# A change to a kernel

A Trainium2 kernel in Tile. Each change is traced through the code before it is run; then its result is given, and at the end why.

## The inputs

From the reference program:

~~~python
D_MODEL = 2048
BATCH = 1
SEQ = 256
DEPTH = 1
GRID_W = 64
CTX_LEN = 256
EPS = 1e-6
MLA_HEADS = 8
MLA_NOPE = 128
MLA_ROPE = 64
MLA_V = 128
MLA_Q_RANK = 512
MLA_KV_RANK = 512
MLA_SCALE = (MLA_NOPE + MLA_ROPE) ** -0.5
ROPE_BASE = 10000.0
NA_HEADS = 4
NA_HEAD_DIM = 128
NA_KH = 8
NA_KW = 16
NA_SCALE = NA_HEAD_DIM ** -0.5
FN_GROUPS = 4
FN_CH = 128
MLA_WIDTH = MLA_HEADS * MLA_V
NA_WIDTH = NA_HEADS * NA_HEAD_DIM
FN_WIDTH = FN_GROUPS * FN_CH
MIX_WIDTH = MLA_WIDTH + NA_WIDTH + FN_WIDTH
IN_SPLITS = (MLA_Q_RANK, MLA_KV_RANK, MLA_ROPE, NA_WIDTH, NA_WIDTH, NA_WIDTH, FN_WIDTH)
IN_COLS = sum(IN_SPLITS)
D_FF = 5632
CONV_W = 3
Q_BLOCK = 128
HEAD_DIM = 64
A_Q_HEADS = 16
A_KV_HEADS = 4
A_GROUP = A_Q_HEADS // A_KV_HEADS
WINDOW = 128
B_HEADS = 16
BLOCK = 128
D_FF_2 = ((8 * D_MODEL // 3 + 255) // 256) * 256
A_Q_W = A_Q_HEADS * HEAD_DIM
A_KV_W = A_KV_HEADS * HEAD_DIM
B_W = B_HEADS * HEAD_DIM
IN_WIDTH = sum(IN_SPLITS_2)
_drawn_inputs = setup_inputs
def setup_inputs(seed=0):
    out = dict(first_inputs(seed))
    for name, value in second_inputs(seed + 1).items():
        if name != "x":
            out[name + "_2"] = value
    return out
def setup_inputs(seed=0):
    import zlib
    import numpy as np
    out = dict(_drawn_inputs(seed))
    spreads = {}
    factors = {'g_attn': 7.577,
     'g_ffn': 3.292,
     'g_q': 8.0,
     'g_kv': 8.0,
     'na_rpb': 8.0,
     'conv_b': 4.058,
     'norm_mix_g_2': 5.144,
     'sink_logits_2': 17.777,
     'norm_ffn_g_2': 4.065,
     'norm_final_g_2': 7.653}
    for name, (base, spread) in spreads.items():
        noise = np.random.default_rng([zlib.crc32(name.encode()), seed]).standard_normal(out[name].shape)
        drawn = base * np.exp(spread * noise) if base else spread * noise
        out[name] = __import__('jax').numpy.asarray(drawn.astype(out[name].dtype))
    for name, factor in factors.items():
        out[name] = (out[name] * factor).astype(out[name].dtype)
    return out
~~~

## The kernel

This version passes the check below. Parts that the changes do not touch are left out, as marked.

~~~python
import numpy as np
import concourse.bass as bass
import concourse.tile as tile
from concourse import mybir
F32 = mybir.dt.float32
F32R = mybir.dt.float32r
AF = mybir.ActivationFunctionType
ALU = mybir.AluOpType
AX = mybir.AxisListType
PSUM = bass.MemoryType.PSUM
P = 128
T = 256
D = 2048
KD = D // P
EPS = 1e-6
NA_SCALE = 128 ** -0.5
MLA_SCALE = 192 ** -0.5
NEG = -1.0e30
HPAIRS = [(0, 4), (1, 5), (2, 6), (3, 7), (8, 12), (9, 13), (10, 14), (11, 15)]
C_ID, C_ONE, C_SEL = 0, 128, 256
C_PERS = 258
C_COS, C_SIN, C_ROT = 258, 514, 770
C_NA = 898
C_DFC, C_DFL, C_DSL = 962, 1218, 1730
# ... lines 25 to 27 left out
C_END = 3138
V_B = 0
V_GATTN, V_GFFN, V_GFIN, V_NMIX, V_NFFN, V_NFIN = 96, 112, 128, 144, 160, 176
V_GQ, V_GKV = 192, 196
V_CB = 200
V_CW = 288
V_END = 552
NMAN = 14
NWIN = 3
NX = 5
class Stream:
# ... lines 39 to 52 left out
        self.raw = {}
# ... lines 54 to 63 left out
        self.held = 0
        self.ready = {}
    @staticmethod
    def ring_of(tag):
        return "win" if tag == "win1" else "raw"
    def pump_dma(self):
        while self.u_dma < len(self.units) and (self.prev[self.u_dma] is None or self.free[self.prev[self.u_dma]]):
            u = self.u_dma
            tag, ap, n, cuts = self.units[u]
            ring = self.ring_of(tag)
            t = self.rawp[ring].tile([P, 1024 if ring == "win" else 2048], F32, tag=ring, name=f"raw{u}", bufs=self.nraw[ring])
            self.nc.sync.dma_start(t[:, :n], ap)
            self.raw[u] = t
            self.u_dma += 1
    def release(self, u):
        self.free[u] = True
        del self.raw[u]
        self.pos += 1
        self.pump_dma()
    def pump(self):
        self.pump_dma()
        while self.pos < len(self.ops):
# ... lines 86 to 89 left out
            if kind == "split":
                if self.s_split >= self.s_take + self.la:
                    break
                hi = self.hip.tile([P, 1024], F32R, tag="hi", name=f"hi{self.s_split}")
                lo = self.lop.tile([P, 1024], F32R, tag="lo", name=f"lo{self.s_split}")
# ... lines 95 to 99 left out
                if last:
                    self.release(u)
                else:
                    self.pos += 1
            elif kind == "auto":
                self.auto(raw)
                self.release(u)
            else:
                break
    def take(self, tag, n=1):
        self.unhold()
        self.held = n - 1
        s = self.s_take
        assert self.subtag[s] == tag, (tag, self.subtag[s])
        self.s_take += 1
        self.pump()
        if n == 1:
            return self.ready.pop(s)
        return [self.ready.pop(s + i) for i in range(n)]
    def unhold(self):
        self.s_take += self.held
        self.held = 0
        self.pump()
    def take_raw(self, tag):
        self.pump()
        kind, u, a, b, last = self.ops[self.pos]
        assert kind == tag, (kind, tag)
        return self.raw[u]
    def done_raw(self):
        self.release(self.ops[self.pos][1])
        self.pump()
def plan(a):
    units = []
    def add(tag, ap, cuts):
        units.append((tag, ap, cuts[-1] if cuts else ap.shape[-1], cuts))
    H2 = (0, 1024, 2048)
    HQ = (0, 768, 1408)
    mods = [a["wmt"][i] for i in range(64)]
    def mod(n, tag="auto"):
        for _ in range(n):
            units.append((tag, mods.pop(0), 2048, None))
    for kt in range(KD):
        add("wma", a["wma"][kt, 0], None)
# ... lines 143 to 146 left out
    add("kr", a["wkr"], H2)
    mod(1)
    for tag, n, m in (("f", 4, 1), ("qn", 4, 1), ("kn", 4, 4), ("vn", 4, 4)):
        for i in range(n):
            add(tag, a["w" + tag][i], H2)
            if m == 4:
                mod(2)
            elif i % 2:
                mod(1)
    for i in range(3):
        add("uq", a["wuq"][i], H2)
        mod(2 if i else 1)
    for i in range(4):
        add("ukv", a["wukv"][i], H2)
        mod(2 if i < 2 else 1)
    mod(NMAN, "man")
    for i in range(16):
        add("out", a["wout"][i], H2)
        if i % 2 and i < 12:
            mod(1)
    def f1(p):
        add("up", a["wup"][2 * p], H2)
        add("up", a["wup"][2 * p + 1], H2)
    def d1(q):
        for ct in range(16):
            add("down", a["wdown"][q, ct], HQ)
    for i in range(22):
        f1(i)
        if mods and i > 5:
            mod(1)
    assert not mods
    for q in range(4):
# ... lines 179 to 189 left out
    def f2(p):
        add("fin", a["wfin"][2 * p], H2)
        add("fin", a["wfin"][2 * p + 1], H2)
    def d2(q):
        for ct in range(16):
            add("fdn", a["wfdn"][q, ct], HQ)
# ... lines 196 to 202 left out
def emit(tc, nc, a, dump=lambda name, t: None):
    V, S, PE = nc.vector, nc.scalar, nc.tensor
    open_pools = []
    def pool(name, bufs=1, side="left", space=None):
        kw = dict(name=name, bufs=bufs, reuse_waits="tile")
        if space is not None:
            kw["space"] = space
        else:
            kw["side"] = side
        cm = tc.tile_pool(**kw)
        p = cm.__enter__()
        open_pools.append(cm)
        p_cm[id(p)] = cm
        return p
    p_cm = {}
    def close(p):
        cm = p_cm.pop(id(p))
        open_pools.remove(cm)
        cm.__exit__(None, None, None)
    def mm(out, l, r, start, stop, **kw):
        PE.matmul(out, l, r, start=start, stop=stop, **kw)
    def mm3(out, wh, wl, xh, xl, first, last, **kw):
        PE.matmul(out, wh, xh, start=first, stop=False, **kw)
        PE.matmul(out, wh, xl, start=False, stop=False, **kw)
        PE.matmul(out, wl, xh, start=False, stop=last, **kw)
    cpool = pool("const")
    wraw = pool("wraw", 4)
# ... lines 230 to 232 left out
    def bg(n=1):
        while n > 0 and bgq:
            try:
                next(bgq[0])
                n -= 1
            except StopIteration:
                bgq.pop(0)
    def bg_all():
        while bgq:
            bg(1)
    def pipe(tasks, lag=(0, 2, 3)):
        n = len(tasks)
        for tick in range(n + lag[-1]):
            for j in reversed(range(len(lag))):
                t = tick - lag[j]
                if 0 <= t < n:
                    tasks[t][j]()
            yield
    cst = cpool.tile([P, C_PERS], F32, name="cst")
    nc.gpsimd.dma_start(cst, a["cst"][:, 0:C_PERS])
# ... lines 253 to 255 left out
    vec = cpool.tile([P, V_END], F32, name="vec")
    nc.gpsimd.dma_start(vec, a["vec"])
    sinks = cpool.tile([P, 16], F32, name="sinks")
    nc.gpsimd.dma_start(sinks, a["sinks"].partition_broadcast(P))
    modc = cpool.tile([P, 64], F32, name="modc")
    small = pool("small", 4)
    keep = pool("keep")
    K8 = keep.tile([P, 8, T], F32R, name="K8")
    def rsqrt_tok(acc, ntt, psp, pstag, name):
        pm = psp.tile([P, 512], F32, tag=pstag, name=f"pm_{name}")
        for t in range(ntt):
            mm(pm[:, t:t + 1], acc[:, t * P:(t + 1) * P], ones[:, 0:1], True, True)
        return pm
    def rsqrt_of(src, n, inv_dim, y):
        m = small.tile([P, 4], F32, tag="rs_m", name="rs_m")
        s = small.tile([P, 4], F32, tag="rs_s", name="rs_s")
        t = small.tile([P, 4], F32, tag="rs_t", name="rs_t")
        m, s, t = m[:, :n], s[:, :n], t[:, :n]
        V.tensor_scalar(m, src, inv_dim, EPS, op0=ALU.mult, op1=ALU.add)
        S.activation(s, m, AF.Sqrt)
        V.reciprocal(y, s)
        V.tensor_tensor(t, y, y, ALU.mult)
        V.tensor_tensor(t, t, m, ALU.mult)
        V.tensor_scalar(t, t, -0.5, 1.5, op0=ALU.mult, op1=ALU.add)
        V.tensor_tensor(y, y, t, ALU.mult)
    def diag_tok(y, ntt):
        dgs = []
        for t in range(ntt):
            dg = small.tile([P, P], F32, tag="rs_d", name="rs_d", bufs=2)
            V.tensor_scalar(dg, ident, y[:, t:t + 1], None, op0=ALU.mult)
            dgs.append(dg)
        return dgs
    def bcast_diag(dgs, pb):
        for t, dg in enumerate(dgs):
            mm(pb[:, t * P:(t + 1) * P], ones, dg, True, True)
    def bcast_tok(y, ntt, psp, pstag, name):
        pb = psp.tile([P, 512], F32, tag=pstag, name=f"pb_{name}")
        for t in range(0, ntt, 2):
            bcast_diag(diag_tok(y[:, t:t + 2], 2), pb[:, t * P:])
        return pb[:, :ntt * P]
    def norm_rows(acc, rb, psp, pstag, wp):
        ps = psp.tile([P, 512], F32, tag=pstag, name="ps_nr")[:, 0:T]
        mm(ps, ones, acc, True, True)
        m = wp.tile([P, T], F32, tag="nr_m", name="nr_m", bufs=1)
        t = wp.tile([P, T], F32, tag="nr_t", name="nr_t", bufs=1)
        V.tensor_scalar(m, ps, 1.0 / D, EPS, op0=ALU.mult, op1=ALU.add)
        S.activation(rb, m, AF.Abs_reciprocal_sqrt)
        V.tensor_tensor(t, rb, m, ALU.mult)
        V.scalar_tensor_tensor(t, t, -0.5, rb, op0=ALU.mult, op1=ALU.mult)
        V.scalar_tensor_tensor(rb, t, 1.5, rb, op0=ALU.add, op1=ALU.mult)
    nmod = [0]
    def mod_mac(raw):
        i = nmod[0]
        nmod[0] += 1
        V.tensor_tensor_reduce(raw, raw, sb, 1.0, 0.0, ALU.mult, ALU.add, modc[:, i:i + 1])
    def mod_step():
        mod_mac(ws.take_raw("man"))
        ws.done_raw()
    sbp = pool("sbp", side="right")
    sb = sbp.tile([P, D], F32, name="sb")
    hp = pool("hp")
    Hh = hp.tile([P, KD, 512], F32R, name="Hh")
    Hl = hp.tile([P, KD, 512], F32R, name="Hl")
    xp = pool("xp", side="right")
    xc = xp.tile([P, KD, 512], F32, name="xc")
    s1 = pool("s1", 2, side="right")
    ws = Stream(nc, plan(a), {"raw": wraw, "win": s1}, whi, wlo, {"raw": 4, "win": NWIN}, 3, lambda raw: mod_mac(raw))
    cvt = s1.tile([P, KD, 2], F32, name="cvt", bufs=1)
    nc.sync.dma_start(cvt, a["cvt"])
    s32 = s1.tile([P, KD, 32], F32, name="s32", bufs=1)
# ... lines 326 to 333 left out
    pcq = [psA.tile([P, 2, 256], F32, tag=f"cq{i}", name=f"pcq{i}") for i in range(2)]
    pckv = [psA.tile([P, 512], F32, tag=f"ck{i}", name=f"pck{i}") for i in range(4)]
    def g1a_q(k):
        hi, lo = wk[0] = ws.take("win1")
        for j in range(4):
            o = pcq[j // 2][:, j % 2]
            for n, (l, r) in enumerate(((hi, Hh), (hi, Hl), (lo, Hh))):
                mm(o, l[:, j * P:(j + 1) * P], r[:, k, 0:T], k == 0 and j % 2 == 0 and n == 0,
                   k == KD - 1 and n == 2, skip_group_check=True)
    def g1a_kv(k, js=range(4)):
        hi, lo = wk[0]
        for j in js:
            mm3(pckv[j], hi[:, 512 + j * P:640 + j * P], lo[:, 512 + j * P:640 + j * P], Hh[:, k], Hl[:, k],
                k == 0, k == KD - 1)
    wk = [None]
    def gemv(kt, half, gps):
        raw = ws.take_raw("wma")
        for kk8 in range(8):
            kk = half * 8 + kk8
            c = kk % 4
            mm(gps[32 * c:32 * c + 32, :], s32[:, kk, :], raw[:, kk8 * 256:(kk8 + 1) * 256],
               kk < 4, kk >= 12, tile_position=(0, 32 * c))
        ws.done_raw()
    def gemv_out(gps):
        gsb = s1.tile([P, 256], F32, tag="gsb", name="gsb")
        V.tensor_copy(gsb, gps)
        return gsb
    def gemv_bank():
        return psG.tile([P, 256], F32, tag="g", name="gps")
    accx = s1.tile([P, 512], F32, name="accx", bufs=1)
    for k in range(KD):
        if k == 0:
            S.activation(accx, xc[:, 0], AF.Square)
        else:
            sq = s1.tile([P, 512], F32, tag="h", name="sq")
# ... lines 369 to 374 left out
    yx = small.tile([P, 4], F32, name="yx", bufs=1)
    pm = rsqrt_tok(accx, 4, psS, "s", "x")
    rsqrt_of(pm[:, 0:4], 4, 1.0 / D, yx)
    rxb = s1.tile([P, 512], F32, name="rxb", bufs=1)
    S.copy(rxb, bcast_tok(yx, 4, psS, "s", "x"))
    b1 = s1.tile([P, 16], F32, name="b1", bufs=1)
    V.tensor_scalar(b1, vec[:, V_B + 16:V_B + 32], 1.0, None, op0=ALU.add)
    for kt in range(KD):
# ... lines 383 to 393 left out
        sps = psS.tile([P, 512], F32, tag="s", name="sps")
        mm(sps[:, 0:2], gsb[:, 0:128], sel, True, True)
        mm(sps[:, 2:4], gsb[:, 128:256], sel, True, True)
        ab = s1.tile([P, 4], F32, tag="ab", name="ab")
# ... lines 398 to 400 left out
        t = s1.tile([P, 512], F32, tag="h", name="xr")
# ... lines 402 to 418 left out
    kr = s2a.tile([P, 512], F32, name="kr")
    qn = s2a.tile([P, 4, T], F32, name="qn")
    kn = s2a.tile([P, 4, 512], F32, name="kn")
    vn = s2a.tile([P, 4, 512], F32, name="vn")
    rqb = s2a.tile([P, T], F32, name="rqb")
    rkb = s2a.tile([P, 512], F32, name="rkb")
    rkt = s2a.tile([P, 8], F32, name="rkt")
    s2b = pool("s2b", side="right")
    cqh, cql = K8[:, 0:4], K8[:, 4:8]
    ckh = s2b.tile([P, 4, 512], F32R, name="ckh")
    ckl = s2b.tile([P, 4, 512], F32R, name="ckl")
    s2f = pool("s2f", side="right")
    fT = s2f.tile([P, 4, T], F32, name="fT")
    rope = s2f.tile([P, 640], F32, name="rope")
# ... lines 433 to 435 left out
    accq = s2w.tile([P, T], F32, name="accq")
    acck = s2w.tile([P, 512], F32, name="acck")
    lat = [x for k in range(4) for x in ((pcq[k // 2][:, k % 2], cqh[:, k], cql[:, k], accq, V_GQ + k, T, k),
                                         (pckv[k], ckh[:, k], ckl[:, k], acck, V_GKV + k, 512, k))]
    for src, h, l, acc, v0, n, k in lat:
        g = vec[:, v0:v0 + 1]
        S.activation(h, src, AF.Identity, scale=g)
        V.scalar_tensor_tensor(l, src, g, h.bitcast(F32), op0=ALU.mult, op1=ALU.subtract)
    for src, h, l, acc, v0, n, k in lat:
        if k == 0:
            S.activation(acc, src, AF.Square)
        else:
            sq = s2w.tile([P, 512], F32, tag="sq", name="sq2", bufs=2)
# ... lines 449 to 456 left out
    def latent_norms():
        pm = pss.tile([P, 512], F32, tag="s", name="pmq")
# ... lines 459 to 463 left out
        rsqrt_of(pm[:, 4:6], 2, 1.0 / 512, rkt[:, 4:6])
        yield
        d = diag_tok(rkt[:, 0:2], 2)
        yield
        pb = pss.tile([P, 512], F32, tag="s", name="pb_q")
        bcast_diag(d, pb)
        S.mul(rqb, pb[:, 0:T], MLA_SCALE)
        d = diag_tok(rkt[:, 2:4], 2)
        yield
        pb = pss.tile([P, 512], F32, tag="s", name="pb_k")
        bcast_diag(d, pb)
        d = diag_tok(rkt[:, 4:6], 2)
        yield
        bcast_diag(d, pb[:, T:])
        S.copy(rkb, pb)
        yield
    bgq.append(latent_norms())
    def unit_T(ps, tag, xh, xl, nk=16, cuts=(8, 16), n1=T, hook=0):
        k = 0
        for c in cuts:
            hi, lo = ws.take(tag)
            base = k
            while k < c:
                j = k - base
                h, l = (xh[k], xl[k]) if isinstance(xh, list) else (xh[:, k, 0:n1], xl[:, k, 0:n1])
                mm3(ps, hi[:, j * P:(j + 1) * P], lo[:, j * P:(j + 1) * P], h, l, k == 0, k == nk - 1)
                k += 1
            bg(hook)
    def gbank(name):
        return psg.tile([P, 512], F32, tag="g", name=name)
    ps = gbank("ps_kr")
    unit_T(ps, "kr", Hh, Hl, n1=512)
    S.copy(kr, ps)
    bg()
    for i in range(4):
# ... lines 499 to 502 left out
        if i % 2:
            S.copy(fT[:, i - 1:i + 1], ps.rearrange("p (a t) -> p a t", a=2))
    for i in range(4):
        if i % 2 == 0:
# ... lines 507 to 511 left out
    for i in range(4):
        ps = gbank("ps_kn")
        unit_T(ps, "kn", Hh, Hl, n1=512)
        S.copy(kn[:, i], ps)
    pv = [pss.tile([P, 512], F32, tag="s", name=f"pv{t}") for t in range(3)]
    pv.append(pso.tile([P, 512], F32, tag="o", name="pv3"))
    for i in range(4):
        for c in range(2):
            hi, lo = ws.take("vn")
            for kk in range(2):
                k = 4 * i + 2 * c + kk
                for t in range(4):
                    for n, (l, r) in enumerate(((Hh, hi), (Hh, lo), (Hl, hi))):
                        mm(pv[t], l[:, k, t * P:(t + 1) * P], r[:, kk * 512:(kk + 1) * 512], k == 0 and n == 0,
                           k == 15 and n == 2)
    for t in range(4):
        if t % 2:
            S.copy(vn[:, t], pv[t])
        else:
            V.tensor_copy(vn[:, t], pv[t])
    bg_all()
# ... lines 533 to 541 left out
    qno = s3o.tile([P, 8, T], F32, name="qno")
    qro = s3o.tile([P, 4, T], F32, name="qro")
    kno = s3o.tile([P, 8, 512], F32, name="kno")
    kro = s3o.tile([P, 512], F32, name="kro")
    vm = s3o.tile([P, 4, 1024], F32, name="vm")
    bm = s3o.tile([P, 2, 4, 256], F32, name="bm")
    nc.gpsimd.dma_start(bm, a["nab"])
    mna = s3o.tile([P, 64], F32, name="mna")
# ... lines 550 to 554 left out
    def split_out(ps_ap, h, l, eng_hi=None):
        S.copy(h, ps_ap)
        V.tensor_tensor(l, ps_ap, h.bitcast(F32), ALU.subtract)
    fp = pool("fp", 2)
    dft = fp.tile([P, 1280], F32, name="dft", bufs=1)
    nc.gpsimd.dma_start(dft, a["cst"][:, C_DFC:C_DFC + 1280])
    wfn = fp.tile([P, 4, P], F32, name="wfn", bufs=1)
# ... lines 562 to 565 left out
    def rotate(src, dst, psp, tag):
        pr = psp.tile([P, 512], F32, tag=tag, name="pr")
        mm(pr[:, 0:T], rotm, src, True, True)
        t1 = fp.tile([P, T], F32, tag="rt", name="rt")
        V.tensor_tensor(t1, pr[:, 0:T], sinb, ALU.mult)
        V.tensor_tensor(dst, src, cosb, ALU.mult)
        V.tensor_tensor(dst, dst, t1, ALU.add)
    def fourier(g):
        st = {}
        def a0():
            pa = pss.tile([P, 2, 256], F32, tag="s", name="pfa")
            for t in range(2):
                mm(pa[:, t], fT[:, g, t * P:(t + 1) * P], dfc, True, True)
            sA = fp.tile([P, 2, 256], F32, tag="fa", name="fa")
            S.copy(sA, pa)
            st["a"] = sA
        def a1():
            sA = st["a"]
            pb = pss.tile([P, 512], F32, tag="s", name="pfb")
            for t in range(2):
                mm(pb[:, 0:T], sA[:, t, 0:128], dfl[:, t], t == 0, False)
                mm(pb[:, 0:T], sA[:, t, 128:256], dsl[:, t], False, t == 1)
            sB = fp.tile([P, T], F32, tag="fb", name="fb")
            V.tensor_copy(sB, pb[:, 0:T])
            st["b"] = sB
        def a2():
            pc = pso.tile([P, 512], F32, tag="o", name="pfc")
            mm(pc[:, 0:T], wfn[:, g], st["b"], True, True)
            split_out(pc[:, 0:T], K8[:, g], K8[:, 4 + g])
        return [a0, a1, a2]
    def krope():
        rotate(kr[:, 0:T], kro[:, 0:T], pso, "o")
        S.copy(kro[:, T:512], kr[:, T:512])
        yield
    bgq.append(krope())
    def bc2(x, n=2):
        return x.unsqueeze(1).to_broadcast([P, n, x.shape[-1]])
    def gate2(ps):
        return ps.rearrange("p (a t) -> p a t", a=2)
# ... lines 605 to 620 left out
    def qrope():
        for j in range(4):
            src = fp.tile([P, T], F32, tag="rsrc", name="rsrc")
            S.copy(src, qro[:, j])
            rotate(src, qro[:, j], pso, "o")
            yield
    bgq.append(qrope())
    bgq.append(pipe([fourier(g) for g in range(4)], (0, 1, 2)))
# ... lines 629 to 643 left out
    onh = opn.tile([P, 4, T], F32R, name="onh")
    onl = opn.tile([P, 4, T], F32R, name="onl")
# ... lines 646 to 648 left out
    def softmax_task(score, bias, mac, vsrc, h, oh, ol, qb, st):
        def f0():
            ps = pss.tile([P, 512], F32, tag="s", name="ps_s")
# ... lines 652 to 654 left out
            nm = small.tile([P, 1], F32, tag="nm", name="nm")
            V.reduce_max(nm, ps, axis=AX.X, negate=True)
            pr = s4.tile([P, 512], F32, tag="p", name="p")
            sm = small.tile([P, 1], F32, tag="sm", name="sm")
# ... lines 659 to 661 left out
            rs = small.tile([P, 1], F32, tag="rsm", name="rsm")
# ... lines 663 to 665 left out
        def f1():
            pt = psg.tile([P, 4, P], F32, tag="g", name="ps_t")
            for k in range(4):
                PE.transpose(pt[:, k], st["p", qb][:, k * P:(k + 1) * P], ident)
            if qb == 0:
                st["pt"] = s4.tile([P, 4, T], F32, tag="pt", name="pt", bufs=2)
            S.copy(st["pt"][:, :, qb * P:(qb + 1) * P], pt)
        def f2():
            if qb == 0:
                return
            o = pso.tile([P, 512], F32, tag="o", name="ps_o")
            for k in range(4):
                mm(o[:, 0:T], vsrc[:, k, h * P:(h + 1) * P], st["pt"][:, k], k == 0, k == 3)
            split_out(o[:, 0:T], oh, ol)
# ... lines 680 to 684 left out
            def score(ps, h=h, qb=qb):
                mm(ps, qn[:, h, qb * P:(qb + 1) * P], kn[:, h], True, True)
# ... lines 687 to 690 left out
            def score(ps, h=h, qb=qb):
                o = 64 * (h % 2)
                mm(ps, qno[:, h, qb * P:(qb + 1) * P], kno[:, h], True, False)
                mm(ps, qro[o:o + 64, h // 2, qb * P:(qb + 1) * P], kro[o:o + 64], False, True)
# ... lines 695 to 716 left out
    X = xres.tile([P, KD, T], F32, name="X")
    for q in range(4):
        nc.gpsimd.dma_start(X[:, 4 * q:4 * q + 4], a["xc"][q][:, :, 0:T])
    acc1 = xres.tile([P, T], F32, name="acc1")
    acc2 = xres.tile([P, T], F32, name="acc2")
    rb = xres.tile([P, T], F32, name="rb")
    rtok = xres.tile([P, 8], F32, name="rtok")
    gt1 = xres.tile([P, 16], F32, name="gt1")
    A2 = xres.tile([P, 16], F32, name="A2")
    B2 = xres.tile([P, 16], F32, name="B2")
    gt2 = xres.tile([P, 16], F32, name="gt2")
# ... lines 728 to 730 left out
    HXh = hx.tile([P, KD, T + 2], F32R, name="HXh")
    HXl = hx.tile([P, KD, T + 2], F32R, name="HXl")
# ... lines 733 to 736 left out
    def accum_sq(acc, src, first, wp, scale=None):
        if first:
            S.activation(acc, src, AF.Square, **({} if scale is None else {"scale": scale}))
        else:
            sq = wp.tile([P, T], F32, tag="sq", name="sq5")
            S.activation(sq, src, AF.Square, **({} if scale is None else {"scale": scale}))
            V.tensor_tensor(acc, acc, sq, ALU.add)
    first = [psg.tile([P, 512], F32, tag="g", name="ps_out") for _ in range(2)]
    for half in range(2):
        for ct in range(4):
            hi, lo = ws.take("out")
            o = first[ct // 2][:, (ct % 2) * T:(ct % 2 + 1) * T]
            for j in range(8):
                k = 8 * half + j
                for n, (w, x) in enumerate(((hi, 0), (hi, 1), (lo, 0))):
                    mm(o, w[:, j * P:(j + 1) * P], o16[x][k], half == 0 and ct % 2 == 0 and j == 0 and n == 0,
                       half == 1 and j == 7 and n == 2, skip_group_check=True)
    for ct in range(16):
        if ct < 4:
            ps = first[ct // 2]
        else:
            if ct % 2 == 0:
                ps = psg.tile([P, 512], F32, tag="g", name="ps_out")
            unit_T(ps[:, (ct % 2) * T:(ct % 2 + 1) * T], "out", o16[0], o16[1])
        for c in (ct - 1, ct) if ct % 2 else ():
            V.scalar_tensor_tensor(X[:, c], ps[:, (c % 2) * T:(c % 2 + 1) * T], gt1[:, c:c + 1], X[:, c],
                                   op0=ALU.mult, op1=ALU.add)
            g = A2[:, c:c + 1]
            S.activation(HXh[:, c, 0:T], X[:, c], AF.Identity, scale=g)
            V.scalar_tensor_tensor(HXl[:, c, 0:T], X[:, c], g, HXh[:, c, 0:T].bitcast(F32), op0=ALU.mult, op1=ALU.subtract)
            accum_sq(acc1, X[:, c], c == 0, w5)
        if ct == 11:
            V.tensor_tensor(B2, modc[:, 32:48], vec[:, V_B + 48:V_B + 64], ALU.add)
            b2 = B2.unsqueeze(2).to_broadcast([P, KD, 2])
            S.copy(HXh[:, :, T:T + 2], b2)
            V.tensor_tensor(HXl[:, :, T:T + 2], b2, HXh[:, :, T:T + 2].bitcast(F32), ALU.subtract)
    dump("X1", X)
    close(w5)
# ... lines 775 to 777 left out
    def norm_tok(acc, y):
        pm = rsqrt_tok(acc, 2, pss, "s", "n")
        rsqrt_of(pm[:, 0:2], 2, 1.0 / D, y)
    hp2 = pool("hp2", side="right")
    Hh = hp2.tile([P, KD, T], F32R, name="Hh2")
    Hl = hp2.tile([P, KD, T], F32R, name="Hl2")
    ap0 = pool("actp0", side="right")
    w6 = pool("w6", 2, side="right")
    def make_h():
        norm_rows(acc1, rb, pss, "s", w6)
        yield
        ht = {}
        for k in range(KD + 1):
            if k < KD:
                ht[k] = w6.tile([P, T], F32, tag="ht", name="ht")
                V.scalar_tensor_tensor(ht[k], X[:, k], A2[:, k:k + 1], rb, op0=ALU.mult, op1=ALU.mult)
                S.activation(Hh[:, k], ht[k], AF.Identity, bias=B2[:, k:k + 1])
            if k:
                j = k - 1
                V.scalar_tensor_tensor(Hl[:, j], ht[j], B2[:, j:j + 1], Hh[:, j].bitcast(F32), op0=ALU.add, op1=ALU.subtract)
            yield
    acts = {}
    aps = [ap0]
    def act_tiles(q):
        if q not in acts:
            pl = aps[q % 2]
            ah = pl.tile([P, 11, T], F32R, tag="ah", name=f"ah{q}")
            al = pl.tile([P, 11, T], F32R, tag="al", name=f"al{q}")
            acts[q] = (ah, al)
        return acts[q]
    def ffn1_pair(p):
        q, j = divmod(p, 11)
        ah, al = act_tiles(q)
        u = w6.tile([P, 2, T], F32, tag="u", name="u")
        if p < NX:
            v = w6.tile([P, 2, T], F32, tag="v", name="v", bufs=1)
            cc = small.tile([P, 2], F32, tag="cc", name="cc", bufs=2)
            pp = (pss, pso, psg)[p % 3]
            ps = [pp.tile([P, 512], F32, tag="sog"[p % 3], name="ps_up0") for i in range(2)]
            for i in range(2):
                unit_T(ps[i][:, 0:T + 2], "up", HXh, HXl, n1=T + 2, hook=1)
            for i in range(2):
                V.tensor_tensor(v[:, i], ps[i][:, 0:T], rb, ALU.mult)
                S.copy(cc[:, i:i + 1], ps[i][:, T:T + 1])
                S.activation(v[:, i], v[:, i], AF.Identity, bias=cc[:, i:i + 1])
            ps = v
        else:
            ps = psg.tile([P, 2, T], F32, tag="g", name="ps_up")
            for i in range(2):
                unit_T(ps[:, i], "up", Hh, Hl)
        for i in range(2):
            col = 44 * i + p
            cw = [vec[:, V_CW + 88 * r + col:V_CW + 88 * r + col + 1] for r in range(3)]
            S.activation(u[:, i], ps[:, i], AF.Identity, bias=vec[:, V_CB + col:V_CB + col + 1], scale=cw[1])
            V.scalar_tensor_tensor(u[:, i, 1:T], ps[:, i, 0:T - 1], cw[0], u[:, i, 1:T], op0=ALU.mult, op1=ALU.add)
            V.scalar_tensor_tensor(u[:, i, 0:T - 1], ps[:, i, 1:T], cw[2], u[:, i, 0:T - 1], op0=ALU.mult, op1=ALU.add)
        sg = w6.tile([P, T], F32, tag="sg", name="sg")
        S.activation(sg, u[:, 0], AF.Silu)
        t = w6.tile([P, T], F32, tag="ht", name="at")
        V.tensor_tensor(t, sg, u[:, 1], ALU.mult)
        S.copy(ah[:, j], t)
        V.tensor_tensor(al[:, j], t, ah[:, j].bitcast(F32), ALU.subtract)
    def down1(q, last_fn):
        ah, al = act_tiles(q)
        for ct in range(16):
            if ct % 2 == 0:
                ps = psg.tile([P, 2, T], F32, tag="g", name="ps_dn")
            unit_T(ps[:, ct % 2], "down", ah, al, nk=11, cuts=(6, 11))
            for c in (ct - 1, ct) if ct % 2 else ():
                V.scalar_tensor_tensor(X[:, c], ps[:, c % 2], gt2[:, c:c + 1], X[:, c], op0=ALU.mult, op1=ALU.add)
                if last_fn:
                    last_fn(c)
    gg = xres.tile([P, 16], F32, name="gg")
    V.tensor_tensor(gg, vec[:, V_GFIN:V_GFIN + 16], vec[:, V_NMIX:V_NMIX + 16], ALU.mult)
    def finish1(ct):
        accum_sq(acc1, X[:, ct], ct == 0, w6)
        accum_sq(acc2, X[:, ct], ct == 0, w6, scale=vec[:, V_GFIN + ct:V_GFIN + ct + 1])
        g = gg[:, ct:ct + 1]
        S.activation(Hh[:, ct], X[:, ct], AF.Identity, scale=g)
        V.scalar_tensor_tensor(Hl[:, ct], X[:, ct], g, Hh[:, ct].bitcast(F32), op0=ALU.mult, op1=ALU.subtract)
    bgq.append(make_h())
    for p in range(22):
        ffn1_pair(p)
        if p == NX - 1:
            bg_all()
            close(hx)
            aps.append(pool("actp1"))
    V.tensor_tensor(gt2, modc[:, 48:64], vec[:, V_B + 80:V_B + 96], ALU.add)
    for q in range(4):
        down1(q, finish1 if q == 3 else None)
        for p in range(11 * (q + 2), min(11 * (q + 3), 44)):
            ffn1_pair(p)
    dump("X2", X)
    close(w6)
# ... lines 872 to 874 left out
    def norms2():
# ... lines 876 to 882 left out
        d = diag_tok(rtok[:, 2:4], 2)
        yield
        pb = pso.tile([P, 512], F32, tag="o", name="pb_n2")
        bcast_diag(d, pb)
        S.copy(rb, pb[:, 0:T])
        d = diag_tok(rtok[:, 0:2], 2)
        yield
        pb = pso.tile([P, 512], F32, tag="o", name="pb_n1")
        bcast_diag(d, pb)
        S.copy(r1b, pb[:, 0:T])
        yield
    bgq.append(norms2())
    bq = pool("bq", side="right")
    qb_ = bq.tile([P, 8, T], F32, name="qb")
    kb_ = bq.tile([P, 8, T], F32, name="kb")
    vb_ = bq.tile([P, 2, 1024], F32, name="vb")
    oap = pool("oap", side="right")
    oah = K8
    oal = oap.tile([P, 8, T], F32R, name="oal")
# ... lines 902 to 909 left out
    gap = c8.tile([P, 16, T], F32, name="ga")
    w8 = pool("w8", 2)
    aq = pool("aq")
    qa_ = aq.tile([P, 8, T], F32, name="qa")
    ka_ = sb[:, 1024:1536].rearrange("p (c t) -> p c t", t=T)
    va_ = sb[:, 1536:2048].rearrange("p (c t) -> p c t", t=T)
    def resid2():
        for ct in range(16):
            V.scalar_tensor_tensor(X[:, ct], X[:, ct], vec[:, V_GFIN + ct:V_GFIN + ct + 1], r1b, op0=ALU.mult, op1=ALU.mult)
            if ct % 4 == 3:
                yield
    def proj_T(tag, n, dst, scale=None):
        for i in range(n):
            if i % 2 == 0:
                ps = psg.tile([P, 512], F32, tag="g", name="ps_" + tag)
            unit_T(ps[:, (i % 2) * T:(i % 2 + 1) * T], tag, Hh, Hl)
            bg(1)
            if i % 2:
                if scale is None:
                    V.tensor_tensor(dst[:, i - 1:i + 1], gate2(ps), bc2(rb), ALU.mult)
                else:
                    V.scalar_tensor_tensor(dst[:, i - 1:i + 1], gate2(ps), scale, bc2(rb), op0=ALU.mult, op1=ALU.mult)
    def proj_N(tag, ncol, nu, dst, c0):
        nk = 16 // nu
        if ncol == 512:
            pn = [psg.tile([P, 512], F32, tag="g", name="ps_" + tag) for t in range(2)]
        else:
            one = psg.tile([P, 512], F32, tag="g", name="ps_" + tag)
# ... lines 938 to 951 left out
    def win_task(j, half, st):
# ... lines 953 to 957 left out
        def f0():
            ps = pss.tile([P, 512], F32, tag="s", name="ps_w")
# ... lines 960 to 962 left out
            s = w8.tile([P, 384], F32, tag="e0", name="sw")
            V.scalar_tensor_tensor(s, d3, slope, ps[:, 0:384], op0=ALU.mult, op1=ALU.add)
            m = small.tile([P, 2], F32, tag="wm", name="wm")
# ... lines 966 to 968 left out
            sm = small.tile([P, 2], F32, tag="wsm", name="wsm")
            S.activation(s[:, 0:128], s[:, 0:128], AF.Exp, bias=m[:, 0:1], accum_out=sm[:, 0:1])
            S.activation(s[:, 128:384], s[:, 128:384], AF.Exp, bias=m[:, 1:2], accum_out=sm[:, 1:2])
            es = small.tile([P, 2], F32, tag="wes", name="wes")
# ... lines 973 to 978 left out
        def f1():
            pt = pss.tile([P, 512], F32, tag="s", name="ps_wt")
            for b in range(3):
                PE.transpose(pt[:, b * P:(b + 1) * P], st["s", half][:, b * P:(b + 1) * P], ident)
            t = w8.tile([P, 384], F32, tag="e1", name="pw")
            S.copy(t, pt[:, 0:384])
            st["t", half] = t
        def f2():
            if half == 0:
                st["o"] = pso.tile([P, 512], F32, tag="o", name="ps_wo")
            t = st["t", half]
            po = st["o"][o:o + 64]
            v = [va_[:, b, kv * 64:kv * 64 + 64] for b in range(2)]
            mm(po[:, 0:128], v[0], t[:, 0:128], True, True, tile_position=(0, o))
            mm(po[:, 128:256], v[0], t[:, 128:256], True, False, tile_position=(0, o))
            mm(po[:, 128:256], v[1], t[:, 256:384], False, True, tile_position=(0, o))
            if half:
                split_out(st["o"][:, 0:T], oah[:, j], oal[:, j])
        return [f0, f1, f2]
    def diag(x):
        return x.rearrange("p (b t) -> p b t", t=128)[:, 0:3:2]
    def stick_task(j, half, st):
        h = 2 * j + half
        o = 64 * half
        def f0():
            z = pss.tile([P, 512], F32, tag="s", name="ps_z")
            st["z", half] = z
            mm(z[:, 0:256], kb_[o:o + 64, j, 0:128], qb_[o:o + 64, j], True, True)
            mm(z[:, 256:384], kb_[o:o + 64, j, 128:256], qb_[o:o + 64, j, 128:256], False, True, skip_group_check=True)
            e = w8.tile([P, 384], F32, tag="e0", name="ez")
            S.activation(e, z[:, 0:384], AF.Abs)
            S.activation(e, e, AF.Exp, scale=-1.0)
            S.activation(e, e, AF.Ln, bias=1.0)
            V.scalar_tensor_tensor(e, z[:, 0:384], 0.0, e, op0=ALU.max, op1=ALU.add)
            V.tensor_tensor(diag(e), diag(e), bc2(m01), ALU.mult)
            st["e", half] = e
        def f1():
            z, e = st["z", half], st["e", half]
            mm(z[:, 0:256], tri, e[:, 0:256], False, True, skip_group_check=True)
            mm(z[:, 256:384], tri, e[:, 256:384], False, True, skip_group_check=True)
            mm(z[:, 128:256], neg1, e[:, 256:384], False, True, skip_group_check=True)
            zd = diag(z[:, 0:384])
            V.tensor_tensor(zd, zd, bc2(mneg), ALU.add)
            t = w8.tile([P, 384], F32, tag="e1", name="at8")
            S.activation(t, z[:, 0:384], AF.Exp)
            st["t", half] = t
        def f2():
            if half == 0:
                st["o"] = pso.tile([P, 512], F32, tag="o", name="ps_so")
            t = st["t", half]
            po = st["o"][o:o + 64]
            mm(po[:, 0:256], vb_[:, 0, h * 64:h * 64 + 64], t[:, 0:256], True, False, tile_position=(0, o))
            mm(po[:, 128:256], vb_[:, 1, h * 64:h * 64 + 64], t[:, 256:384], False, True, tile_position=(0, o))
            if half:
                split_out(st["o"][:, 0:T], obh[:, j], obl[:, j])
        return [f0, f1, f2]
    def pair_tasks(fn):
        ts = []
        for j in range(8):
            st = {}
            ts += [fn(j, 0, st), fn(j, 1, st)]
        return ts
# ... lines 1041 to 1053 left out
    obh = obp.tile([P, 8, T], F32R, name="obh")
    obl = obp.tile([P, 8, T], F32R, name="obl")
    bgq.append(pipe(pair_tasks(stick_task)))
    bgq.append(resid2())
    proj_N("vb", 512, 4, vb_, 512)
    for i in range(16):
        if i % 2 == 0:
            ps = psg.tile([P, 512], F32, tag="g", name="ps_ga")
        unit_T(ps[:, (i % 2) * T:(i % 2 + 1) * T], "ga", Hh, Hl)
        if i % 2:
            V.tensor_tensor(gap[:, i - 1:i + 1], gate2(ps), bc2(rb), ALU.mult)
        bg(1)
    bg_all()
# ... lines 1067 to 1070 left out
    for i in range(16):
        pg = psg.tile([P, 512], F32, tag="g", name="ps_gb")
        unit_T(pg[:, 0:T], "gb", Hh, Hl)
        sgb = w8.tile([P, T], F32, tag="e0", name="sgb")
        V.tensor_tensor(sgb, pg[:, 0:T], rb, ALU.mult)
        S.activation(sgb, sgb, AF.Sigmoid)
        py = psg.tile([P, 2, T], F32, tag="g", name="ps_y")
# ... lines 1078 to 1081 left out
        t = w8.tile([P, T], F32, tag="e1", name="mg")
# ... lines 1083 to 1089 left out
    for k in range(KD):
        S.copy(Hh[:, k], gap[:, k])
        V.tensor_tensor(Hl[:, k], gap[:, k], Hh[:, k].bitcast(F32), ALU.subtract)
    close(w8)
    close(c8)
    hp3 = pool("hp3")
    H3h = hp3.tile([P, KD, T], F32R, name="H3h")
    H3l = hp3.tile([P, KD, T], F32R, name="H3l")
    w9 = pool("w9", 2)
    for ct in range(16):
        if ct % 2 == 0:
            ps = psg.tile([P, 2, T], F32, tag="g", name="ps_out2")
        unit_T(ps[:, ct % 2], "out2", Hh, Hl)
        if ct % 2:
            V.tensor_tensor(X[:, ct - 1:ct + 1], ps, X[:, ct - 1:ct + 1], ALU.add)
        for c in (ct - 1, ct) if ct % 2 else ():
            accum_sq(acc1, X[:, c], c == 0, w9)
            g = vec[:, V_NFFN + c:V_NFFN + c + 1]
            S.activation(H3h[:, c], X[:, c], AF.Identity, scale=g)
            V.scalar_tensor_tensor(H3l[:, c], X[:, c], g, H3h[:, c].bitcast(F32), op0=ALU.mult, op1=ALU.subtract)
    dump("X3", X)
    close(w9)
    close(hp2)
    aps = [pool(f"actp2{i}", side="right") for i in range(2)]
    w6 = pool("w62", 2, side="right")
    acts = {}
    def ffn2_pair(p):
        q, j = divmod(p, 11)
        ah, al = act_tiles(q)
        ps = psg.tile([P, 2, T], F32, tag="g", name="ps_fin")
        for i in range(2):
            unit_T(ps[:, i], "fin", H3h, H3l)
        if p == 0:
            norm_rows(acc1, rb, pso, "o", w6)
        u = w6.tile([P, 2, T], F32, tag="u", name="u2")
        V.tensor_tensor(u, ps, bc2(rb), ALU.mult)
        sg = w6.tile([P, T], F32, tag="sg", name="sg2")
        S.activation(sg, u[:, 0], AF.Silu)
        t = w6.tile([P, T], F32, tag="ht", name="at2")
        V.tensor_tensor(t, sg, u[:, 1], ALU.mult)
        S.copy(ah[:, j], t)
        V.tensor_tensor(al[:, j], t, ah[:, j].bitcast(F32), ALU.subtract)
    def down2(q):
        ah, al = act_tiles(q)
        for ct in range(16):
            if ct % 2 == 0:
                ps = psg.tile([P, 2, T], F32, tag="g", name="ps_dn2")
            unit_T(ps[:, ct % 2], "fdn", ah, al, nk=11, cuts=(6, 11))
            if ct % 2:
                V.tensor_tensor(X[:, ct - 1:ct + 1], ps, X[:, ct - 1:ct + 1], ALU.add)
                if q == 3:
                    accum_sq(acc1, X[:, ct - 1], ct == 1, w6)
                    accum_sq(acc1, X[:, ct], False, w6)
    for p in range(22):
        ffn2_pair(p)
    for q in range(4):
        down2(q)
        for p in range(11 * (q + 2), min(11 * (q + 3), 44)):
            ffn2_pair(p)
    dump("X4", X)
    norm_rows(acc1, rb, pso, "o", w6)
    for ct in range(16):
        V.scalar_tensor_tensor(X[:, ct], X[:, ct], vec[:, V_NFIN + ct:V_NFIN + ct + 1], rb, op0=ALU.mult, op1=ALU.mult)
        if ct % 4 == 3:
            nc.sync.dma_start(a["out"][:, ct - 3:ct + 1], X[:, ct - 3:ct + 1])
    for p in (w6, aps[1], aps[0], hp3):
        close(p)
    while open_pools:
        open_pools.pop().__exit__(None, None, None)
def constants():
# ... lines 1160 to 1183 left out
    c[:, C_NA:C_NA + 64] = np.tile(np.where(ok, 0.0, NEG), (2, 1))
# ... lines 1185 to 1201 left out
def layout(x, c, ctx, c_ctx, w_mod, b_mod, g_attn, g_ffn, w_in, g_q, w_uq, g_kv, w_ukv, na_rpb, w_fnet,
           w_out, w_up, conv_w, conv_b, w_down, g_final, norm_mix_g_2, w_in_2, sink_logits_2,
           w_branch_a_2, w_branch_b_2, w_out_2, norm_ffn_g_2, w_ffn_in_2, w_ffn_down_2, norm_final_g_2):
    A = np.ascontiguousarray
    def cols(w):
        k, n = w.shape
        return A(w.reshape(k // P, P, n // P, P).transpose(2, 1, 0, 3)).reshape(n // P, P, k)
    def wide(w, nc_, nk):
        k, n = w.shape
        v = w.reshape(k // (nk * P), nk, P, n // nc_, nc_).transpose(3, 0, 2, 1, 4)
        return A(v).reshape(-1, P, nk * nc_)
    def feat(v):
        return v.reshape(-1, P).T
# ... lines 1215 to 1250 left out
    def quarters(w):
        return A(w.reshape(4, 11, P, 16, P).transpose(0, 3, 2, 1, 4)).reshape(4, 16, P, 1408)
# ... lines 1253 to 1277 left out
def kernel(**inputs):
# ... lines 1279 to 1282 left out
    aps = {n: nc.dram_tensor(n + "_in", v.shape, mybir.dt.from_np(v.dtype), kind="ExternalInput").ap()
           for n, v in arrays.items()}
    aps["out"] = nc.dram_tensor("out_0", (P, KD, T), F32, kind="ExternalOutput").ap()
# ... lines 1286 to 1292 left out
~~~

## The check

Each version is built for the chip and then run in the instruction-level simulator with its race detector on. The run must end, and the outputs must be finite and agree with the reference within bounds. A version can fail by a data race, a semaphore race, a deadlock, NaN or inf, wrong values, a read of memory that it has not written, or a refusal by the build. The simulator fills memory that was never written with NaN and refuses most reads of bytes that still belong to an earlier tile. Tile gives a tile its slot at its first write; tiles of one tag take their slots in the order in which the code first writes them, while other ready work may be reordered; a deadlock over slots is found when the kernel is built.

## Change 1, to the kernel above

~~~diff
--- before.py
+++ after.py
@@ -155,14 +155,13 @@
                 mod(1)
     for i in range(3):
         add("uq", a["wuq"][i], H2)
-        mod(2 if i else 1)
     for i in range(4):
         add("ukv", a["wukv"][i], H2)
-        mod(2 if i < 2 else 1)
+        mod(1 if i else 0)
     mod(NMAN, "man")
     for i in range(16):
         add("out", a["wout"][i], H2)
-        if i % 2 and i < 12:
+        if i < 12 and i % 6 != 5:
             mod(1)
     def f1(p):
         add("up", a["wup"][2 * p], H2)
@@ -240,6 +239,16 @@
     def bg_all():
         while bgq:
             bg(1)
+    evq = []
+    def step():
+        for g in list(evq):
+            try:
+                next(g)
+            except StopIteration:
+                evq.remove(g)
+    def step_all():
+        while evq:
+            step()
     def pipe(tasks, lag=(0, 2, 3)):
         n = len(tasks)
         for tick in range(n + lag[-1]):
@@ -488,6 +497,7 @@
                 h, l = (xh[k], xl[k]) if isinstance(xh, list) else (xh[:, k, 0:n1], xl[:, k, 0:n1])
                 mm3(ps, hi[:, j * P:(j + 1) * P], lo[:, j * P:(j + 1) * P], h, l, k == 0, k == nk - 1)
                 k += 1
+            step()
             bg(hook)
     def gbank(name):
         return psg.tile([P, 512], F32, tag="g", name=name)
@@ -805,38 +815,46 @@
             al = pl.tile([P, 11, T], F32R, tag="al", name=f"al{q}")
             acts[q] = (ah, al)
         return acts[q]
-    def ffn1_pair(p):
+    def ffn1_evac(p, ps, pre):
         q, j = divmod(p, 11)
         ah, al = act_tiles(q)
         u = w6.tile([P, 2, T], F32, tag="u", name="u")
-        if p < NX:
+        if pre:
             v = w6.tile([P, 2, T], F32, tag="v", name="v", bufs=1)
             cc = small.tile([P, 2], F32, tag="cc", name="cc", bufs=2)
+            for i in range(2):
+                V.tensor_tensor(v[:, i], ps[i][:, 0:T], rb, ALU.mult)
+                S.copy(cc[:, i:i + 1], ps[i][:, T:T + 1])
+            yield
+            for i in range(2):
+                S.activation(v[:, i], v[:, i], AF.Identity, bias=cc[:, i:i + 1])
+            ps = v
+        cw = [[vec[:, c:c + 1] for c in range(V_CW + 44 * i + p, V_END, 88)] for i in range(2)]
+        for i in range(2):
+            S.activation(u[:, i], ps[:, i], AF.Identity, bias=vec[:, V_CB + 44 * i + p:V_CB + 44 * i + p + 1], scale=cw[i][1])
+        for i in range(2):
+            V.scalar_tensor_tensor(u[:, i, 1:T], ps[:, i, 0:T - 1], cw[i][0], u[:, i, 1:T], op0=ALU.mult, op1=ALU.add)
+            V.scalar_tensor_tensor(u[:, i, 0:T - 1], ps[:, i, 1:T], cw[i][2], u[:, i, 0:T - 1], op0=ALU.mult, op1=ALU.add)
+        yield
+        sg = w6.tile([P, T], F32, tag="sg", name="sg")
+        S.activation(sg, u[:, 0], AF.Silu)
+        t = w6.tile([P, T], F32, tag="at", name="at")
+        V.tensor_tensor(t, sg, u[:, 1], ALU.mult)
+        yield
+        S.copy(ah[:, j], t)
+        V.tensor_tensor(al[:, j], t, ah[:, j].bitcast(F32), ALU.subtract)
+    def ffn1_pair(p):
+        if p < NX:
             pp = (pss, pso, psg)[p % 3]
             ps = [pp.tile([P, 512], F32, tag="sog"[p % 3], name="ps_up0") for i in range(2)]
             for i in range(2):
                 unit_T(ps[i][:, 0:T + 2], "up", HXh, HXl, n1=T + 2, hook=1)
-            for i in range(2):
-                V.tensor_tensor(v[:, i], ps[i][:, 0:T], rb, ALU.mult)
-                S.copy(cc[:, i:i + 1], ps[i][:, T:T + 1])
-                S.activation(v[:, i], v[:, i], AF.Identity, bias=cc[:, i:i + 1])
-            ps = v
         else:
             ps = psg.tile([P, 2, T], F32, tag="g", name="ps_up")
             for i in range(2):
                 unit_T(ps[:, i], "up", Hh, Hl)
-        for i in range(2):
-            col = 44 * i + p
-            cw = [vec[:, V_CW + 88 * r + col:V_CW + 88 * r + col + 1] for r in range(3)]
-            S.activation(u[:, i], ps[:, i], AF.Identity, bias=vec[:, V_CB + col:V_CB + col + 1], scale=cw[1])
-            V.scalar_tensor_tensor(u[:, i, 1:T], ps[:, i, 0:T - 1], cw[0], u[:, i, 1:T], op0=ALU.mult, op1=ALU.add)
-            V.scalar_tensor_tensor(u[:, i, 0:T - 1], ps[:, i, 1:T], cw[2], u[:, i, 0:T - 1], op0=ALU.mult, op1=ALU.add)
-        sg = w6.tile([P, T], F32, tag="sg", name="sg")
-        S.activation(sg, u[:, 0], AF.Silu)
-        t = w6.tile([P, T], F32, tag="ht", name="at")
-        V.tensor_tensor(t, sg, u[:, 1], ALU.mult)
-        S.copy(ah[:, j], t)
-        V.tensor_tensor(al[:, j], t, ah[:, j].bitcast(F32), ALU.subtract)
+        evq.append(ffn1_evac(p, ps, p < NX))
+        step()
     def down1(q, last_fn):
         ah, al = act_tiles(q)
         for ct in range(16):
@@ -860,6 +878,7 @@
         ffn1_pair(p)
         if p == NX - 1:
             bg_all()
+            step_all()
             close(hx)
             aps.append(pool("actp1"))
     V.tensor_tensor(gt2, modc[:, 48:64], vec[:, V_B + 80:V_B + 96], ALU.add)
@@ -868,6 +887,7 @@
         for p in range(11 * (q + 2), min(11 * (q + 3), 44)):
             ffn1_pair(p)
     dump("X2", X)
+    step_all()
     close(w6)
     for p in reversed(aps):
         close(p)
@@ -1113,22 +1133,27 @@
     aps = [pool(f"actp2{i}", side="right") for i in range(2)]
     w6 = pool("w62", 2, side="right")
     acts = {}
-    def ffn2_pair(p):
+    def ffn2_evac(p, ps):
         q, j = divmod(p, 11)
         ah, al = act_tiles(q)
+        u = w6.tile([P, 2, T], F32, tag="u", name="u2")
+        V.tensor_tensor(u, ps, bc2(rb), ALU.mult)
+        sg = w6.tile([P, T], F32, tag="sg", name="sg2")
+        S.activation(sg, u[:, 0], AF.Silu)
+        yield
+        t = w6.tile([P, T], F32, tag="at", name="at2")
+        V.tensor_tensor(t, sg, u[:, 1], ALU.mult)
+        S.copy(ah[:, j], t)
+        yield
+        V.tensor_tensor(al[:, j], t, ah[:, j].bitcast(F32), ALU.subtract)
+    def ffn2_pair(p):
         ps = psg.tile([P, 2, T], F32, tag="g", name="ps_fin")
         for i in range(2):
             unit_T(ps[:, i], "fin", H3h, H3l)
         if p == 0:
             norm_rows(acc1, rb, pso, "o", w6)
-        u = w6.tile([P, 2, T], F32, tag="u", name="u2")
-        V.tensor_tensor(u, ps, bc2(rb), ALU.mult)
-        sg = w6.tile([P, T], F32, tag="sg", name="sg2")
-        S.activation(sg, u[:, 0], AF.Silu)
-        t = w6.tile([P, T], F32, tag="ht", name="at2")
-        V.tensor_tensor(t, sg, u[:, 1], ALU.mult)
-        S.copy(ah[:, j], t)
-        V.tensor_tensor(al[:, j], t, ah[:, j].bitcast(F32), ALU.subtract)
+        evq.append(ffn2_evac(p, ps))
+        step()
     def down2(q):
         ah, al = act_tiles(q)
         for ct in range(16):
~~~

### Trace

1. Hunks in order.
- `plan`: "auto" mod units move from the uq/ukv stage to the out stage and the up loop; touches when the columns of `modc` are written.
- `evq`, `step`, `step_all`: a new generator queue.
- `unit_T`: calls `step()` after each cut, before `bg(hook)`.
- `ffn1_pair` is split; evacuation becomes generator `ffn1_evac`; touches `u`, `v` (bufs=1), `cc`, `sg`, new tag "at" in `w6`, `ah`/`al`, `rb`, PSUM tags s, o, g; `cw` is re-indexed.
- `step_all()` at `p == NX - 1`, before `close(hx)`.
- `step_all()` before `close(w6)`.
- `ffn2_pair` is split likewise; tag "at" in `w62`.

2. Mod counts. Before: kr 1; f 2, qn 2, kn 8, vn 8; uq 1+2+2 = 5; ukv 2+2+1+1 = 6. That is 32, plus any calls in lines 143 to 146, which are left out. Then "man" 14 (46), out at i = 1,3,5,7,9,11 gives 6 (52), and the up loop takes the rest. With none hidden, the rest is 12, at i = 6..17, and the total is 64.
After: kr to vn 21, uq 0, ukv 3, so 24. "man" 14 gives 38. Out at i = 0,1,2,3,4,6,7,8,9,10 gives 10, so 48. The up loop runs i = 6..21, 16 units, so 64. `assert not mods` holds exactly.

3. Readers of `modc`. `mod_mac` writes `modc[:, i:i + 1]` with i counting up in stream order.
- `gt2` reads 48:64 after the 22-pair loop. Mod 63 sits after `f1(21)`, directly behind the last "up" unit. `take` moves `s_take` and pumps; splits run up to `la` = 3 subs ahead, and an "auto" op runs whenever `pos` reaches it. At the last "up" take, `pos` has passed that unit's final split, so the auto op has been emitted. Column 63 is written before `gt2`.
- `B2` reads 32:48 at `ct == 11`. Mod 47 follows out unit 10. At ct == 11 out unit 11 has been taken, which lies behind mod 47 in the stream. Closed by stream order.
- `gt1` and `A2` are formed in left-out lines 728 to 730 region. By layout 64 = gt1, A2 or B2 blocks of 16: `B2` is 32:48 (bias V_B+48), `gt2` 48:64 (V_B+80), so `gt1` and `A2` draw on 0:32. After "man", 38 columns are written, which covers 0:32. The exact lines are left out.

4. `cw` indices. `range(V_CW + 44*i + p, V_END, 88)`: for i=0, p=0 it gives 288, 376, 464, and 552 is excluded. For i=1, p=43 it gives 375, 463, 551. Three entries each, equal to the old `V_CW + 88*r + col`.

5. `rb` against its first reader. `make_h` is queued in `bgq`; its first trip runs `norm_rows(acc1, rb, ...)`. Pair 0 has 4 cuts with hook=1, so `bg(1)` on the first cut emits it, provided `bgq` holds nothing older, as in the old code. The first segment of evac 0 runs after all four cuts. `rb` is written first.

6. Step timing for p < NX. Evac has four segments: A (`v`, `cc` written), B (`v` bias, `u` written from `v`), C (`sg`, `t`), D (`ah`, `al`). A runs in `ffn1_pair(p)`. Pair p+1 has 4 cuts: B, C, D, with D ending in StopIteration on step 3. Evac p is finished before evac p+1 starts. So `v` (bufs=1) is last read in B before the next `v` is written, and `u` never has more than one live tile. PSUM `ps` is released after A.
`act_tiles(q)` and `aps`: q=0 uses `ap0`; q=1 first appears at p=11, after `aps.append` at p=4.

7. Step timing for p ≥ NX. Segments: A (`u` from PSUM, all PSUM reads), B (`sg`, `t`), C (`ah`, `al`). A runs immediately, so tag "g" is released as before. B and C run on cuts 1 and 2 of the next `unit_T` calls.

8. Is `ah`/`al` written before `down1` reads it? Order: pairs 0..21, down1(0), pairs 22..32, down1(1), pairs 33..43, down1(2), down1(3).
- down1(0) reads q=0, finished long before; evac 21 (q=1, j=10) completes on its first two cuts.
- down1(1) reads q=1; evac 32 (q=2) completes inside it.
- down1(2) reads q=2; evac 43 (q=3) completes inside it, before down1(3).
No down reads the quarter still pending.

9. Slot reuse of "ah"/"al" (bufs 1 per pool). `ah2` shares `ap0` with `ah0`. Its first write is segment C of evac 22, during pair 23, after all of down1(0) was emitted. `ah3` first written after down1(1). Within down1(0), evac 21 writes `ah1`, which already holds its slot. No write waits on a reader emitted later.

10. Tag change "ht" to "at". `make_h` uses "ht" with two live tiles; `t` now has its own tag, so the deferred `t` cannot cycle with them. Growth: 2 × 256 × 4 B = 2 KiB per partition in `w6`. In `w62` "at" replaces "ht", so no growth. The total cannot be formed from the printed lines; the growth is small but the budget is unknown.

11. Engine cycles. Deferred ACT and DVE work now interleaves with weight splits. Segments read only `u`, `sg`, `t`, `v`, which depend on earlier-emitted work. Split tiles wait on matmuls emitted earlier. Every wait points backwards in program order.
`bg_all()` then `step_all()` at p=4: `make_h` has already finished by then, and `step_all()` emits evac 4's B, C, D. None reads `HXh`. PSUM tag "s": `norm_rows` takes one during pair 0 while `ps[0]` holds one and `ps[1]` is unwritten; the sequence is unchanged, with release at A as before.

12. FFN2. Segment A writes `u` and `sg` at once, with `rb` written at p == 0 by `norm_rows` just before. B writes `t` and `ah`, C writes `al`. `acts` and `aps` are rebound before any evac starts, and `evq` is empty after the `step_all()` before `close(w6)`. Evac 43 finishes in down2(2). There is no final `step_all`, yet `evq` is empty by down2(3), so nothing is dropped. The final `norm_rows` overwrites `rb` after all A segments.

13. `sb` is read by `mod_mac` until pair 21 instead of 17. Its reuse as `ka_`/`va_` comes in the second block, far later. `step()` in earlier `unit_T` calls finds `evq` empty.

14. Weighing. No certain fault was found. The riskiest new accesses are `B2` reading column 47 and `gt2` reading column 63; the first is closed by `if i < 12 and i % 6 != 5` placing the tenth mod before out unit 11, the second by the pump reaching the auto op. Residual risks: the left-out `gt1`/`A2` lines, the count of `mod_step` calls matched to stream position, and 2 KiB more SBUF. The forecast is a pass.

Verdict before the run: it passes the check (chance of passing: 77 in 100).

### Result

The version passed the check.

## Why change 1 passed

A near version deadlocked:

~~~text
DeadlockException: Deadlock detected!
Tile raw144_4949 (needed by I-4950, InstDMACopy from kernel.py::75) is waiting for a slot of tag 'raw' of pool 'wraw' (bufs=4); all of that tag's slots are held by raw140_4635, raw141_4724, raw142_4794, raw143_4871.
Tile ht_4941 (needed by I-4942, InstTensorScalarPtr from kernel.py::803) is waiting for a slot of tag 'ht' (without tag= or offset=, a tile's tag is its name) of pool 'w6' (bufs=2); all of that tag's slots are held by at_4939, ht_4905.
If the tiles on a line above must be live at the same time, raise bufs= for their tag or give some of them another tag.
  line 1311, in kernel: with tile.TileContext(nc) as tc:
~~~

From that version to this one:

~~~diff
--- before.py
+++ after.py
@@ -839,5 +839,5 @@
         sg = w6.tile([P, T], F32, tag="sg", name="sg")
         S.activation(sg, u[:, 0], AF.Silu)
-        t = w6.tile([P, T], F32, tag="ht", name="at")
+        t = w6.tile([P, T], F32, tag="at", name="at")
         V.tensor_tensor(t, sg, u[:, 1], ALU.mult)
         yield
@@ -1142,5 +1142,5 @@
         S.activation(sg, u[:, 0], AF.Silu)
         yield
-        t = w6.tile([P, T], F32, tag="ht", name="at2")
+        t = w6.tile([P, T], F32, tag="at", name="at2")
         V.tensor_tensor(t, sg, u[:, 1], ALU.mult)
         S.copy(ah[:, j], t)
~~~

The weakest place is the deferred `t` in `ffn1_evac`. It is written, then a `yield` follows, and it is read only at the next `step()`. In `unit_T`, `step()` is followed by `bg(hook)`, which runs one trip of `make_h` in between.

`make_h` needs both "ht" slots of `w6` (bufs=2), because it writes `ht[k]` before `Hl[:, j]` reads the previous tile. With `tag="ht", name="at"`, three tiles are live on two slots.

The message shows this: `ht_4941` waits while `at_4939` and `ht_4905` hold the slots. I-4942 is likely the `scalar_tensor_tensor` that writes `ht[k]`. The last readers of both holders, the `Hl` and `al` writes, are VectorE instructions emitted after it, which likely closes the cycle. The `raw144_4949` wait is likely a consequence. The first clash is likely at the second cut of pair 1, with k = 4.

The rule comes from the message: tiles of one tag that are live together cannot outnumber its bufs. `tag="at"` gives `t` its own slots and leaves two to `make_h`. The original kernel shared "ht" safely because it emitted the write and both reads of `t` with no `make_h` trip between them. The deadlock was found while building, so no program reached a chip.

The trace in hindsight. One sentence of step 11 is false: the deferred segments do not read only `u`, `sg`, `t` and `v`, since they also read `cc`, `vec` and `ah[:, j]`. These too are written by earlier-emitted work, so its conclusion holds. Step 10 decided the case: with its own tag, the deferred `t` cannot cycle with the two live "ht" tiles. Step 14 ranked `B2` and `gt2` as riskiest, while the fault shown by a run lay in the tag.

The counts hold: 24, 38, 48 and 64 mod units, and `cw` columns 375, 463 and 551.

Step 2 rested on left-out `plan` lines. Step 3 rested on the left-out part of `pump` and guessed the columns of `gt1` and `A2`. Step 5 assumed an empty `bgq`.

The pass settles the extra 2 KiB for the build, and the `modc` order in the simulator. The chip is not run.

To carry over. When a change puts a `yield` between a tile's write and its last read, list every generator that can run in that gap. Then count the live tiles of that tag against its bufs.
